# A change to a kernel

A Trainium2 kernel in Tile for eight cores. Each change is traced through the code before it is run; then its result is given, and at the end why.

## The inputs

From the reference program:

~~~python
D_MODEL = 1024
BATCH = 1
SEQ = 512
DEPTH = 1
CHUNK = 64
N_LEFT_CHUNKS = 8
BAND = (N_LEFT_CHUNKS + 1) * CHUNK
HEAD_DIM = 64
N_HEADS_A = 8
N_HEADS_B = 8
WIDTH_A = N_HEADS_A * HEAD_DIM
WIDTH_B = N_HEADS_B * HEAD_DIM
POOL_WINDOWS = (2, 4, 8, 16)
N_POOL_GROUPS = len(POOL_WINDOWS)
POOL_GROUP_DIM = D_MODEL // 8
WIDTH_C = N_POOL_GROUPS * POOL_GROUP_DIM
N_BRANCHES = 3
MAX_REL_DIST = 2 * CHUNK
REL_TABLE = MAX_REL_DIST + CHUNK
D_FF = 2816
CONV_WIDTH = 3
Q_BLOCK = 128
EPS = 1e-6
IN_SIZES = (WIDTH_A, WIDTH_A, WIDTH_A, WIDTH_B, WIDTH_B, WIDTH_B, WIDTH_C,
            N_BRANCHES * D_MODEL)
IN_COLS = sum(IN_SIZES)
IN_SPLITS = [int(v) for v in np.cumsum(IN_SIZES)[:-1]]
kernel_name = "hybrid_chunk_causal_gated_branches"
_drawn_inputs = setup_float32
def setup_float32(seed: int = 0) -> dict:
    key = jax.random.key(0)
    ks = jax.random.split(key, 20)
    f32 = jnp.float32
    n = lambda k, shape, s: jax.random.normal(k, shape, f32) * s
    L = DEPTH
    return {
        "x": n(ks[0], (BATCH, SEQ, D_MODEL), 1.0),
        "norm_mix": 1.0 + n(ks[1], (L, D_MODEL), 0.05),
        "w_in": n(ks[2], (L, D_MODEL, IN_COLS), D_MODEL ** -0.5),
        "b_gate": n(ks[3], (L, N_BRANCHES * D_MODEL), 0.1),
        "q_norm_a": 1.0 + n(ks[4], (L, HEAD_DIM), 0.05),
        "k_norm_a": 1.0 + n(ks[5], (L, HEAD_DIM), 0.05),
        "rel_bias_a": n(ks[6], (L, N_HEADS_A, REL_TABLE), 0.5),
        "w_pool": n(ks[7], (L, N_POOL_GROUPS, POOL_GROUP_DIM, POOL_GROUP_DIM), POOL_GROUP_DIM ** -0.5),
        "pool_scale": 1.0 + n(ks[8], (L, WIDTH_C), 0.1),
        "w_branch_a": n(ks[9], (L, WIDTH_A, D_MODEL), WIDTH_A ** -0.5),
        "w_branch_b": n(ks[10], (L, WIDTH_B, D_MODEL), WIDTH_B ** -0.5),
        "w_branch_c": n(ks[11], (L, WIDTH_C, D_MODEL), WIDTH_C ** -0.5),
        "w_out": n(ks[12], (L, D_MODEL, D_MODEL), D_MODEL ** -0.5),
        "norm_ffn": 1.0 + n(ks[13], (L, D_MODEL), 0.05),
        "w_up": n(ks[14], (L, D_MODEL, 2 * D_FF), D_MODEL ** -0.5),
        "conv_w": n(ks[15], (L, CONV_WIDTH, 2 * D_FF), CONV_WIDTH ** -0.5),
        "conv_b": n(ks[16], (L, 2 * D_FF), 0.02),
        "w_down": n(ks[17], (L, D_FF, D_MODEL), D_FF ** -0.5),
    }
def setup_float32(seed=0):
    import zlib
    import numpy as np
    out = dict(_drawn_inputs(seed))
    spreads = {}
    factors = {'q_norm_a': 8.0, 'k_norm_a': 8.0, 'conv_b': 4.229}
    for name, (base, spread) in spreads.items():
        noise = np.random.default_rng([zlib.crc32(name.encode()), seed]).standard_normal(out[name].shape)
        drawn = base * np.exp(spread * noise) if base else spread * noise
        out[name] = __import__('jax').numpy.asarray(drawn.astype(out[name].dtype))
    for name, factor in factors.items():
        out[name] = (out[name] * factor).astype(out[name].dtype)
    return out
def setup_inputs():
    return {k: jnp.asarray(v).astype(jnp.bfloat16) for k, v in setup_float32(0).items()}
~~~

## The kernel

This version passes the check below.

~~~python
import contextlib
import ml_dtypes
import numpy as np
import concourse.bass as bass
from concourse import mybir
from concourse.replica_groups import get_cc_xor_peer_info
AF = mybir.ActivationFunctionType
ALU = mybir.AluOpType
AX = mybir.AxisListType
BF = mybir.dt.bfloat16
FH = mybir.dt.float16
F32 = mybir.dt.float32
ALL = ("core_a", "core_b", "hbm")
G = [list(range(8))]
S = 512
D = 1024
EPS = 1e-6
FT = ((0, 128), (128, 128), (256, 96))
def input_shard_spec():
    return {
        "rel_bias_a": (None, ALL, None),
        "b_gate": (None, ALL),
        "pool_scale": (None, ALL),
        "w_down": (None, None, ALL),
    }
def _consts():
    n = np.arange(128)
    eye = (n[:, None] == n[None, :]).astype(np.float32)
    anti = (n[:, None] == 127 - n[None, :]).astype(np.float32)
    tri = np.where(n[:, None] >= n[None, :], -8.0, 0.0)
    strict = np.where(n[:, None] >= n[None, :], -1e30, 0.0)
    chunk = np.where((n[:, None] < 64) & (n[None, :] >= 64), -1e30, 0.0)
    return eye.astype(ml_dtypes.bfloat16), np.concatenate([anti, tri, strict, chunk], 1).astype(ml_dtypes.bfloat16)
def _bands():
    out = np.zeros((8, 128, 384), np.float32)
    t = np.arange(128)
    for c in range(8):
        win = (2, 4, 8, 16)[c // 2]
        for blk, first in ((0, True), (1, False)):
            cnt = np.minimum(t + 1, win) if first else np.full(128, win)
            inside = (t[:, None] <= t[None, :]) & (t[:, None] > t[None, :] - win)
            out[c, :, blk * 128:(blk + 1) * 128] = inside / cnt[None, :] - np.eye(128)
        out[c, :, 256:384] = ((t[:, None] - 128) > t[None, :] - win) / win
    return out.astype(np.float16)
def kernel(tc, ins, outs):
    nc = tc.nc
    out = outs[0]
    pid = nc.partition_id()
    eye, csts = _consts()
    eye_d = nc.inline_tensor(eye, "kc_eye")
    cst_d = nc.inline_tensor(csts, "kc_consts")
    band_d = nc.inline_tensor(_bands(), "kc_bands")
    ET = mybir.EngineType
    def mm(o, l, r, start=True, stop=True):
        return nc.tensor.matmul(o, l, r, start=start, stop=stop)
    with tc.sbuf_pool(name="sb", bufs=1) as sb, tc.psum_pool(name="ps", bufs=4) as psp, \
            tc.tile_pool(name="dr", bufs=1, space=bass.MemoryType.DRAM) as dr, \
            tc.sbuf_pool(name="wk", bufs=2) as wk, \
            tc.manual_schedule(engines={ET.PE, ET.Activation, ET.DVE, ET.SP, ET.Pool}):
        def pg(shape, dt=F32):
            return psp.tile(shape, dt, name="bank_g", tag="g")
        def pz(shape, dt=F32):
            return psp.tile(shape, dt, name="bank_z", tag="z")
        x = ins["x"]
        w_in = ins["w_in"][0].rearrange("(t p) c -> p t c", p=128)
        nc.scalar.preload_act_table_set("natural_log_exp_and_others")
        xt = sb.tile([128, 4, D], BF, name="xt", tag="big0")
        rows1 = sb.tile([8, 128], BF, name="rows1")
        idb = sb.tile([128, 128], BF, name="idb")
        cst = sb.tile([128, 512], BF, name="cst")
        band = sb.tile([128, 384], FH, name="band")
        wqkv = sb.tile([128, 8, 3, 2, 64], BF, name="wqkv")
        wu = sb.tile([128, 8, 128], BF, name="wu")
        wg = sb.tile([128, 8, 384], BF, name="wg")
        erow = sb.tile([1, 192], BF, name="erow")
        erel = sb.tile([1, 512], FH, name="erel")
        rows = sb.tile([128, 128], BF, name="rows")
        ext = dr.tile([1, 512], FH, name="ext")
        hk = sb.tile([128, 256], FH, name="hk")
        wp = sb.tile([128, 128], BF, name="wp")
        crow = sb.tile([128, 352], BF, name="crow")
        xo = sb.tile([128, D], BF, name="xo")
        def ldw(xx):
            for br in range(2):
                nc.sync.dma_start(out=wqkv[:, :, xx, br, :],
                                  in_=w_in[:, :, bass.ds(pid * 64 + (br * 1536 + xx * 512), 64)])
        nc.gpsimd.dma_start(out=rows1[:], in_=ins["norm_mix"][0].rearrange("(t p) -> t p", p=128))
        nc.gpsimd.dma_start(out=erow[:], in_=ins["rel_bias_a"][0])
        nc.gpsimd.memset(rows[:], 0.0)
        nc.gpsimd.dma_start(out=rows[0:1, 0:64], in_=ins["q_norm_a"][:, :])
        nc.gpsimd.dma_start(out=rows[1:2, 0:64], in_=ins["k_norm_a"][:, :])
        nc.gpsimd.dma_start(out=rows[2:3, 0:64], in_=ins["pool_scale"][:, :])
        nc.gpsimd.dma_start(out=rows[3:6, :], in_=ins["b_gate"][0].rearrange("(t p) -> t p", p=128))
        nc.gpsimd.dma_start(out=rows[6:14, :], in_=ins["norm_ffn"][0].rearrange("(t p) -> t p", p=128))
        nc.gpsimd.memset(erel[:], 0.0)
        nc.gpsimd.tensor_tensor(erel[0:1, 64:256], erow[:], erow[0:1, 191:192].broadcast_to([1, 192]), ALU.subtract)
        nc.gpsimd.dma_start(out=ext[:], in_=erel[:])
        fin = [sb.tile([128, 8, 128], BF, name=f"fin{b}") for b in range(4)]
        def ldx(i):
            nc.sync.dma_start(out=xt[:, i, :], in_=x[0, 128 * i:128 * (i + 1), :])
        ldx(0)
        nc.sync.dma_start(out=idb[:], in_=eye_d[:, :])
        for i in range(1, 4):
            ldx(i)
        ldw(0)
        ldw(1)
        nc.sync.dma_start(out=cst[:], in_=cst_d[:, :])
        ldw(2)
        nc.sync.dma_start(out=wu[:], in_=w_in[:, :, bass.ds((pid // 2) * 128 + 3072, 128)])
        e0 = ext[0:1, 0:256]
        nc.sync.dma_start(out=hk[:], in_=bass.AP(tensor=e0.tensor, offset=e0.offset, ap=[[1, 128], [1, 256]]))
        for h in range(2):
            nc.sync.dma_start(out=wg[:, 4 * h:4 * h + 4], in_=w_in[:, 4 * h:4 * h + 4, bass.ds(pid * 384 + 3584, 384)])
        nc.sync.dma_start(out=band[:], in_=band_d[bass.ds(pid, 1), :, :].rearrange("o p c -> p (o c)"))
        nc.sync.dma_start(out=wp[:, 0:64], in_=ins["w_pool"][0, bass.ds(pid // 2, 1), :, bass.ds((pid % 2) * 64, 64)]
                          .rearrange("o c e -> c (o e)"))
        fill = sb.tile([128, 640], BF, name="fill")
        nc.vector.memset(fill[:, 0:128], -8.0)
        nc.vector.memset(fill[:, 384:640], 1.0)
        eps = sb.tile([128, 1], F32, name="eps")
        nc.vector.memset(eps[:], EPS)
        nc.vector.memset(fill[:, 128:256], 0.0)
        nc.vector.memset(fill[0:64, 128:192], 1.0 / 64)
        nc.vector.memset(fill[64:128, 192:256], 1.0 / 64)
        nc.vector.memset(fill[:, 256:384], 1.0 / 1024)
        I = idb[:]
        J = cst[:, 0:128]
        TRI = cst[:, 128:256]
        STRICT = cst[:, 256:384]
        CHUNK = cst[:, 384:512]
        NEG8 = fill[:, 0:128]
        ON64 = fill[:, 128:256]
        ON1K = fill[:, 256:384]
        ONE = fill[:, 384:640]
        def warm(n, cols=512):
            for _ in range(n):
                wps = pg([128, 512])
                mm(wps[:, 0:cols], fill[:, 0:128], fill[:, 0:cols])
        warm(3)
        hT = sb.tile([128, 8, S], FH, name="hT", tag="big1")
        qps = pg([128, S])
        kps = pg([128, S])
        ss = sb.tile([128, 4], F32, name="ss")
        rs = sb.tile([128, 4], F32, name="rs")
        rhl = sb.tile([128, 4], FH, name="rhl")
        rbs = sb.tile([128, S], F32, name="rbs")
        vec1 = sb.tile([128, 8], F32, name="vec1")
        tps = {}
        def stage_a(i):
            junk = wk.tile([128, D], BF, name="junk", bufs=1)
            nc.scalar.activation(junk[:], xt[:, i, :], AF.Square, scale=1.0 / 32, accum_out=ss[:, i:i + 1])
        def stage_t(i):
            tps[i] = [pz([128, 4, 128], BF) for _ in range(2)] if i == 0 else [pz([128, 8, 128], BF)]
            for k in range(8):
                t = tps[i][k // 4] if i == 0 else tps[i][0]
                nc.tensor.transpose(t[:, k % 4 if i == 0 else k, :], xt[:, i, 128 * k:128 * k + 128], I)
        def stage_e(i):
            n = 8 // len(tps[i])
            for j, t in enumerate(tps[i]):
                nc.vector.tensor_tensor(hT[:, n * j:n * j + n, 128 * i:128 * i + 128], t[:],
                                        vec1[:, n * j:n * j + n].unsqueeze(2).broadcast_to([128, n, 128]), ALU.mult)
        def stage_q(i, xx, dst):
            sl = slice(128 * i, 128 * i + 128)
            for k in range(8):
                mm(dst[:, sl], wqkv[:, k, xx], hT[:, k, sl], k == 0, k == 7)
        vp1 = pg([128, 8])
        mm(vp1[:], rows1[:], idb[0:8, 0:8])
        nc.vector.tensor_copy(vec1[:], vp1[:])
        for i in range(4):
            stage_a(i)
            stage_t(i)
            stage_e(i)
        nc.scalar.activation(rs[:], ss[:], AF.Ln, bias=eps[:])
        nc.scalar.activation(rs[:], rs[:], AF.Exp, scale=-0.5)
        qa = sb.tile([128, S], FH, name="qa")
        ka = sb.tile([128, S], FH, name="ka")
        nc.gpsimd.memset(wp[:, 64:128], 0.0)
        nc.gpsimd.memset(qa[64:128, :], 0.0)
        nc.gpsimd.memset(ka[64:128, :], 0.0)
        nc.gpsimd.tensor_copy(rhl[:], rs[:])
        nc.gpsimd.memset(crow[:], 0.0)
        nc.gpsimd.memset(xo[64:128, :], 0.0)
        for b in range(4):
            nc.gpsimd.memset(fin[b][:], 0.0)
        for i in range(3):
            stage_q(i, 0, qps)
        for i in range(2):
            stage_q(i, 1, kps)
        stage_q(3, 0, qps)
        rb = pg([128, S])
        for i in range(4):
            mm(rb[:, 128 * i:128 * i + 128], rhl[:, i:i + 1].broadcast_to([128, 128]), I)
        nc.scalar.copy(rbs[:], rb[:])
        for i in (2, 3):
            stage_q(i, 1, kps)
        qsc = sb.tile([128, S], FH, name="qsc")
        ksc = sb.tile([64, S], FH, name="ksc")
        kz = sb.tile([128, S], FH, name="kz")
        nc.gpsimd.memset(kz[0:64, :], 0.0)
        nc.vector.tensor_tensor(qsc[:], qps[:], rbs[:], ALU.mult)
        nc.vector.tensor_tensor(kz[64:128], kps[64:128], rbs[64:128], ALU.mult)
        nc.vector.tensor_tensor(ksc[:], kps[0:64], rbs[0:64], ALU.mult)
        vp = pz([128, 16])
        mm(vp[:], rows[:], I[:, 0:16])
        vec = sb.tile([128, 16], F32, name="vec")
        nc.vector.tensor_copy(vec[:], vp[:])
        gffn = vec[:, 6:14]
        nbg = sb.tile([128, 3], F32, name="nbg")
        nc.gpsimd.tensor_scalar_mul(nbg[:], vec[:, 3:6], 0.5)
        psc = sb.tile([64, 1], F32, name="psc")
        nc.gpsimd.tensor_scalar_mul(psc[:], vec[0:64, 2:3], 0.5)
        gq = sb.tile([64, 1], F32, name="gq")
        nc.gpsimd.tensor_scalar_mul(gq[:], vec[0:64, 0:1], 0.125)
        gk = vec[0:64, 1:2]
        wb = []
        for n, nm in enumerate(("w_branch_c", "w_branch_b", "w_branch_a")):
            t = sb.tile([128, 4, D], BF, name=f"wb{n}")
            src = ins[nm][0].rearrange("(p j) d -> p j d", j=4)
            for h in range(2):
                nc.sync.dma_start(out=t[:, 2 * h:2 * h + 2], in_=src[:, 2 * h:2 * h + 2])
            wb.append(t)
        nc.sync.dma_start(out=xo[0:64], in_=x[0, bass.ds(pid * 64, 64), :])
        nc.sync.dma_start(out=crow[0:6, :],
                          in_=ins["conv_w"][0].rearrange("j (h c) -> h j c", h=2)[:, :, bass.ds(pid * 352, 352)])
        nc.sync.dma_start(out=crow[6:8, :],
                          in_=ins["conv_b"][0].rearrange("(h c) -> h c", h=2)[:, bass.ds(pid * 352, 352)])
        wo = sb.tile([128, 8, D], BF, name="wo")
        for h in range(4):
            nc.sync.dma_start(out=wo[:, 2 * h:2 * h + 2, :],
                              in_=ins["w_out"][0, 256 * h:256 * h + 256, :].rearrange("(t p) d -> p t d", p=128))
        w_up = ins["w_up"][0].rearrange("(t p) c -> p t c", p=128)
        sq = sb.tile([128, S], BF, name="sq")
        rr = sb.tile([128, S], F32, name="rr")
        zs, zc, sp, ws = {}, {}, {}, {}
        def W(j):
            return S - 128 * j
        def z_mm(j):
            mm(zs[j][:, 0:W(j)], kz[:, 128 * j:128 * j + 128], qsc[:, 128 * j:S], True, False)
        def z_mask(j, last):
            mm(zs[j][:, 0:128], I, STRICT, False, last)
        def b_z(js):
            for j in js:
                zs[j] = pz([128, S])
                z_mm(j)
            for j in js:
                z_mask(j, True)
        def b_min(j):
            zc[j] = wk.tile([128, S], F32, name="zc", tag="f32w", bufs=5)
            nc.vector.tensor_scalar_min(zc[j][:, 0:W(j)], zs[j][:, 0:W(j)], 320.0)
        def b_e(j):
            nc.scalar.activation(zc[j][:, 0:W(j)], zc[j][:, 0:W(j)], AF.Exp, scale=0.125)
        def b_l(j):
            nc.scalar.activation(zc[j][:, 0:W(j)], zc[j][:, 0:W(j)], AF.Ln, bias=1.0)
        def b_sp(j):
            sp[j] = sb.tile([128, S], BF, name=f"sp{j}")
            nc.vector.scalar_tensor_tensor(sp[j][:, 0:W(j)], zs[j][:, 0:W(j)], 0.125, zc[j][:, 0:W(j)],
                                           ALU.mult, ALU.max)
        def b_c(j):
            z_mask(j, False)
            mm(zs[j][:, 0:W(j)], TRI, sp[j][:, 0:W(j)], False, j == 3)
            for jj in range(j + 1, 4):
                mm(zs[j][:, 128 * (jj - j):W(j)], NEG8, sp[jj][:, 0:W(jj)], False, jj == 3)
        def b_w(j):
            ws[j] = sb.tile([128, S], BF, name=f"w{j}")
            nc.scalar.activation(ws[j][:, 0:W(j)], zs[j][:, 0:W(j)], AF.Exp, scale=0.125)
        st, pm, pts = {}, {}, {}
        def a_s(i):
            n = 128 * (i + 1)
            st[i] = pg([128, S])
            s_ = st[i]
            mm(s_[:, 0:n], qa[:, 128 * i:128 * i + 128], ka[:, 0:n], True, False)
            mm(s_[:, 128 * i:n], hk[:, 0:128], J, False, False)
            if i > 0:
                mm(s_[:, 128 * (i - 1):128 * i], hk[:, 128:256], J, False, False)
            mm(s_[:, 128 * i + 64:n], I, CHUNK[:, 64:128], False, True)
        nms, sms = {}, {}
        def a_max(i):
            nms[i] = wk.tile([128, 1], F32, name="nm", bufs=4)
            nc.vector.tensor_reduce(nms[i][:], st[i][:, 0:128 * (i + 1)], AX.X, ALU.max, negate=True)
        def a_exp(i):
            n = 128 * (i + 1)
            pm[i] = wk.tile([128, S], BF, name="p", bufs=4)
            sms[i] = wk.tile([128, 1], F32, name="sm", bufs=4)
            nc.scalar.activation(pm[i][:, 0:n], st[i][:, 0:n], AF.Exp, bias=nms[i][:], accum_out=sms[i][:])
        def a_nrm(i):
            n = 128 * (i + 1)
            nc.vector.reciprocal(sms[i][:], sms[i][:])
            nc.vector.tensor_scalar_mul(pm[i][:, 0:n], pm[i][:, 0:n], sms[i][:])
        def a_t(i, pool, copy):
            pt = pool([128, 4, 128], BF)
            for j in range(i + 1):
                nc.tensor.transpose(pt[:, j, :], pm[i][:, 128 * j:128 * j + 128], I)
            pts[i] = wk.tile([128, 4, 128], BF, name="pts", bufs=4)
            copy(pts[i][:, 0:i + 1], pt[:, 0:i + 1])
        def a_pv(i):
            for j in range(i + 1):
                mm(oap[:, 128 * i:128 * i + 128], vv[:, j, :], pts[i][:, j, :], j == 0, j == i)
        gt = sb.tile([128, 3, S], BF, name="gt")
        gps = {}
        def g_mm(b, k0, k1):
            if k0 == 0:
                gps[b] = pg([128, S])
            for k in range(k0, k1):
                mm(gps[b][:], wg[:, k, 128 * b:128 * b + 128], hT[:, k, :], k == 0, k == 7)
        gsc = sb.tile([128, 3, S], FH, name="gsc")
        def g_r(b):
            nc.vector.tensor_tensor(gsc[:, b, :], gps[b][:], rbs[:], ALU.mult)
        def g_t(b):
            nc.scalar.activation(gt[:, b, :], gsc[:, b, :], AF.Tanh, scale=0.5, bias=nbg[:, b:b + 1])
        def xchg(dst, src, stream, **kw):
            with tc.collective(replica_groups=G, shared_outs=[dst], sems=1, stream=stream) as cc:
                (recv,) = cc.sems
                inc = cc.remote_dma_broadcast_einops(dst, src, remote_sem=recv, **kw)
                cc.wait_inc(recv, inc, acquire=[dst])
        vv = sb.tile([128, 4, 128], BF, name="vv")
        uu = sb.tile([128, 4, 128], BF, name="uu")
        def v_mm(ps, i, w):
            sl = slice(128 * i, 128 * i + 128)
            for k in range(8):
                mm(ps[:, i, :], hT[:, k, sl], w(k), k == 0, k == 7)
        def v_w(k):
            return wqkv[:, k, 2]
        def u_w(k):
            return wu[:, k, :]
        oc = sb.tile([64, S], BF, name="oc")
        oa = sb.tile([64, S], BF, name="oa")
        ob = sb.tile([128, S], BF, name="ob")
        pl = sb.tile([128, S], BF, name="pl")
        gr = sb.tile([128, 8, 3, 64], BF, name="gr")
        okt = [sb.tile([128, 4, 64], BF, name=f"okt{n}") for n in range(3)]
        class Sends:
            def __init__(self, dsts, stream):
                self.stack = contextlib.ExitStack()
                self.cc = self.stack.enter_context(
                    tc.collective(replica_groups=G, shared_outs=dsts, sems=len(dsts) + 1, stream=stream))
                self.srcs = []
            def send(self, dst, src, **kw):
                cc = self.cc
                sem = cc.sems[len(self.srcs)]
                inc = cc.remote_dma_broadcast_einops(dst, src, remote_sem=sem, local_sem=cc.sems[-1], **kw)
                cc.wait_inc(sem, inc, acquire=[dst])
                self.srcs.append(src)
            def close(self):
                n = len(self.srcs) * nc.gpsimd.remote_dma_broadcast_local_sem_inc
                self.cc.wait_inc(self.cc.sems[-1], n, acquire_for_writing=self.srcs, block_collective=True)
                self.stack.close()
        x2b = sb.tile([128, 8, 64], BF, name="x2b")
        h2c = sb.tile([128, 4, S + 2], FH, name="h2c")
        nc.gpsimd.memset(h2c[:, :, 0:2], 0.0)
        us = [sb.tile([128, S + 2], FH, name=f"us{n}") for n in range(2)]
        for n in range(2):
            nc.gpsimd.memset(us[n][:, 0:2], 0.0)
        h2f = [sb.tile([128, 4, S + 2], FH, name=f"h2p{h}") for h in range(2)]
        for h in range(2):
            nc.gpsimd.memset(h2f[h][:, :, 0:2], 0.0)
        h2p = [t[:, :, 2:S + 2] for t in h2f]
        r2a = sb.tile([128, 8, 64], FH, name="r2a")
        x2r = sb.tile([128, 8, 64], BF, name="x2r")
        mid = Sends([o[:] for o in okt] + [gr[:, :, 0:2], gr[:, :, 2],
                                           h2p[0][:, 0:1], h2p[0][:, 1:2], h2p[0][:, 2:4], h2p[1][:, 0:2], h2p[1][:, 2:4], r2a[:], x2r[:]], "m")
        def o_send(n, o):
            mid.send(okt[n][:], o.rearrange("p (c s) -> p c s", c=8), rearrange="R (p j) S s -> S (R p) j s",
                     sizes={"p": 16})
        vps = pg([128, 4, 128])
        nc.scalar.activation(sq[0:64, :], qsc[0:64, :], AF.Square)
        nc.scalar.activation(sq[64:128, :], ksc[0:64, :], AF.Square)
        v_mm(vps, 0, v_w)
        v_mm(vps, 1, v_w)
        b_z((3, 2, 1, 0))
        sps = pg([128, S])
        mm(sps[:], ON64, sq[:])
        v_mm(vps, 2, v_w)
        v_mm(vps, 3, v_w)
        ups = pg([128, 4, 128])
        for i in range(4):
            v_mm(ups, i, u_w)
        b_min(3)
        b_min(2)
        b_min(1)
        b_min(0)
        nc.scalar.activation(rr[:], sps[:], AF.Ln, bias=eps[:])
        nc.scalar.activation(rr[:], rr[:], AF.Exp, scale=-0.5)
        b_e(3)
        b_e(2)
        b_l(3)
        b_l(2)
        nc.vector.scalar_tensor_tensor(qa[0:64, :], qsc[0:64, :], gq[:], rr[0:64, :], ALU.mult, ALU.mult)
        nc.vector.scalar_tensor_tensor(ka[0:64, :], ksc[0:64, :], gk, rr[64:128, :], ALU.mult, ALU.mult)
        b_e(1)
        b_e(0)
        b_l(1)
        b_l(0)
        for i in range(4):
            nc.vector.tensor_scalar_mul(vv[:, i, :], vps[:, i, :], rs[:, i:i + 1])
        b_sp(3)
        b_sp(2)
        a_s(3)
        a_s(2)
        a_max(3)
        a_max(2)
        g_mm(0, 0, 4)
        z_mm(3)
        z_mm(2)
        b_c(3)
        b_c(2)
        a_exp(3)
        a_exp(2)
        b_sp(1)
        b_sp(0)
        for i in range(4):
            nc.scalar.activation(uu[:, i, :], ups[:, i, :], AF.Copy, scale=rs[:, i:i + 1])
        a_s(1)
        a_s(0)
        g_mm(0, 4, 8)
        z_mm(1)
        z_mm(0)
        b_c(1)
        b_c(0)
        a_max(1)
        a_max(0)
        b_w(3)
        b_w(2)
        a_exp(1)
        a_exp(0)
        b_w(1)
        b_w(0)
        g_r(0)
        a_nrm(3)
        a_nrm(2)
        a_nrm(1)
        a_nrm(0)
        nc.scalar.preload_act_table_set("silu_and_others")
        g_t(0)
        g_mm(1, 0, 8)
        g_r(1)
        g_t(1)
        ops_ = pz([128, S])
        for j in range(4):
            mm(ops_[:, 128 * j:S], vv[:, j, :], ws[j][:, 0:W(j)], j == 0, j == 3)
        nc.vector.tensor_scalar_mul(ob[64:128], ops_[64:128], 0.5)
        o_send(1, ob[64:128])
        mid.send(gr[:, :, 0:2], gt[:, 0:2].rearrange("p b (c s) -> p b c s", c=8), rearrange="R p b S s -> S p R b s")
        pp = pg([128, S])
        for i in range(4):
            sl = slice(128 * i, 128 * i + 128)
            mm(pp[:, sl], uu[:, i, :], band[:, 0:128] if i == 0 else band[:, 128:256], True, i == 0)
            if i:
                mm(pp[:, sl], uu[:, i - 1, :], band[:, 256:384], False, True)
        nc.scalar.copy(pl[:], pp[:])
        cv = sb.tile([128, 3, 8], F32, name="cv")
        FS = (slice(0, 256, 2), slice(1, 256, 2), slice(256, 352))
        for i, (o, n) in enumerate(FT):
            cp = pz([128, 8])
            mm(cp[0:n, :], crow[:, FS[i]], I[:, 0:8])
            nc.scalar.copy(cv[0:n, i, :], cp[0:n, :])
        wug = sb.tile([128, 8, 352], BF, name="wug")
        wuv = sb.tile([128, 8, 352], BF, name="wuv")
        def ldu(w_, c0, h):
            hs_ = slice(4 * h, 4 * h + 4)
            nc.gpsimd.memset(w_[0:1, hs_, 0:1], 0.0)
            nc.sync.dma_start(out=w_[:, hs_], in_=w_up[:, hs_, bass.ds(pid * 352 + c0, 352)])
        g_mm(2, 0, 4)
        mp = pg([128, S])
        mm(mp[:], wp[:], pl[:])
        nc.vector.tensor_scalar_mul(oc[:], mp[0:64], psc[:])
        o_send(0, oc[:])
        ldu(wug, 0, 0)
        a_t(0, pg, nc.scalar.copy)
        a_t(1, pg, nc.scalar.copy)
        a_t(2, pz, nc.vector.tensor_copy)
        a_t(3, pz, nc.vector.tensor_copy)
        g_mm(2, 4, 8)
        g_r(2)
        g_t(2)
        mid.send(gr[:, :, 2], gt[:, 2].rearrange("p (c s) -> p c s", c=8), rearrange="R p S s -> S p R s")
        oap = psp.tile([128, S], F32, name="oap", tag="z")
        for i in range(4):
            a_pv(i)
        nc.vector.tensor_scalar_mul(oa[:], oap[0:64], 0.5)
        o_send(2, oa[:])
        ldu(wug, 0, 1)
        ldu(wuv, 2816, 0)
        ldu(wuv, 2816, 1)
        gv = gr[:].rearrange("p r b s -> p (r b) s")
        ys = {}
        def y_mm(n, t0, t1):
            y = pg([128, t1 - t0, 64])
            for t in range(t0, t1):
                for j in range(4):
                    mm(y[:, t - t0, :], wb[n][:, j, 128 * t:128 * t + 128], okt[n][:, j, :], j == 0, j == 3)
            return y
        x2q = []
        def xo_mm(q):
            x2q.append(pz([128, 2, 64]))
            for t in range(2):
                c0 = 256 * q + 128 * t
                mm(x2q[q][:, t, :], xo[:, c0:c0 + 128], I[:, 0:64], t == 0, False)
        for q in range(3):
            xo_mm(q)
        parts = {}
        for n, b in ((1, 1), (0, 2)):
            y = [y_mm(n, 0, 8)] if n == 1 else [y_mm(n, 0, 4), y_mm(n, 4, 8)]
            m_ = sb.tile([128, 8, 64], BF, name=f"m{n}")
            parts[n] = m_
            ys[n] = y
            if n == 1:
                xo_mm(3)
        mt = sb.tile([128, 8, 64], BF, name="mt")
        m_ = sb.tile([128, 8, 64], BF, name="m2")
        lo, hi = slice(0, 4), slice(4, 8)
        ya = {h: y_mm(2, h.start, h.stop) for h in (lo, hi)}
        def gate_mul(dst, n, b, h, y):
            nc.vector.scalar_tensor_tensor(dst[:, h], gv[:, 8 * b + h.start:8 * b + h.stop, :], 1.0, y, ALU.add, ALU.mult)
        P, Q = parts[1], parts[0]
        gate_mul(P, 1, 1, lo, ys[1][0][:, lo])
        gate_mul(Q, 0, 2, lo, ys[0][0][:])
        gate_mul(P, 1, 1, hi, ys[1][0][:, hi])
        nc.vector.tensor_tensor(P[:, lo], P[:, lo], Q[:, lo], ALU.add)
        gate_mul(m_, 2, 0, lo, ya[lo][:])
        nc.vector.tensor_tensor(mt[:, lo], P[:, lo], m_[:, lo], ALU.add)
        gate_mul(Q, 0, 2, hi, ys[0][1][:])
        gate_mul(m_, 2, 0, hi, ya[hi][:])
        nc.vector.tensor_tensor(P[:, hi], P[:, hi], Q[:, hi], ALU.add)
        nc.vector.tensor_tensor(mt[:, hi], P[:, hi], m_[:, hi], ALU.add)
        for k0 in (0, 4):
            for q in range(4):
                for t in range(2):
                    c0 = 256 * q + 128 * t
                    for k in range(k0, k0 + 4):
                        mm(x2q[q][:, t, :], wo[:, k, c0:c0 + 128], mt[:, k, :], False, k == 7 and t == 1)
        sq2 = sb.tile([128, 8, 64], BF, name="sq2")
        nc.scalar.preload_act_table_set("natural_log_exp_and_others")
        for q in range(4):
            x2g = sb.tile([128, 2, 64], FH, name=f"x2g{q}")
            gf = gffn[:, 2 * q:2 * q + 2].unsqueeze(2).broadcast_to([128, 2, 64])
            nc.vector.tensor_tensor(x2g[:], x2q[q][:], gf, ALU.mult)
            for a, b in ((0, 1), (1, 2)) if q == 0 else ((0, 2),):
                c0 = 2 * (q % 2)
                mid.send(h2p[q // 2][:, c0 + a:c0 + b].rearrange("p t (c s) -> p t c s", c=8), x2g[:, a:b],
                        repeat="R p t s -> S p t R s")
            nc.scalar.activation(sq2[:, 2 * q:2 * q + 2], x2q[q][:], AF.Square)
        s2 = pg([128, 64])
        for t in range(8):
            mm(s2[:], ON1K, sq2[:, t, :], t == 0, t == 7)
        r2 = sb.tile([128, 64], F32, name="r2")
        r2b = sb.tile([128, 64], FH, name="r2b")
        nc.scalar.activation(r2[:], s2[:], AF.Ln, bias=eps[:])
        nc.scalar.activation(r2b[:], r2[:], AF.Exp, scale=-0.5)
        mid.send(r2a[:], r2b[:], repeat="R p s -> S p R s")
        for q in range(4):
            nc.scalar.copy(x2b[:, 2 * q:2 * q + 2], x2q[q][:])
        nc.scalar.preload_act_table_set("silu_and_others")
        mid.send(x2r[:], x2b[:], rearrange="R p S s -> S p R s")
        wdx = sb.tile([128, 8, 3, 2, 64], BF, name="wdx", tag="wqkv")
        wdx = wdx[:].rearrange("p t x b c -> p (t x b c)")
        wd = wdx[:, 0:2048].rearrange("p (r i c) -> p r i c", r=8, i=2)
        wd2 = wdx[:, 2048:2816].rearrange("p (j c) -> p j c", j=6)
        wdv = ins["w_down"][0].rearrange("(r f) c -> r f c", f=352)
        wdt = (wd[:, :, 0, :], wd[:, :, 1, :], wd2)
        nc.gpsimd.memset(wdx[:, 0:2816:128], 0.0)
        nc.sync.dma_start(out=wdx[:, 0:2048].rearrange("p (r c) -> p r c", r=8),
                          in_=wdv[:, 0:256, :].rearrange("r (p i) c -> p r (i c)", i=2))
        for r in range(8):
            nc.sync.dma_start(out=wdx[16 * r:16 * r + 16, 2048:2816],
                              in_=wdv[r, 256:352, :].rearrange("(p j) c -> p (j c)", j=6))
        mid.close()
        r2v = r2a[:].rearrange("p r s -> p (r s)")
        ag0 = sb.tile([128, 2, 8, 256], BF, name="ag0", tag="big0")
        ag1 = sb.tile([128, 2, 8, 256], BF, name="ag1", tag="big1")
        ag2 = sb.tile([128, 2, 6, 256], BF, name="ag2", tag="wb0")
        agh = {(i, h): t[:, h] for i, t in enumerate((ag0, ag1, ag2)) for h in range(2)}
        ac = Sends(list(agh.values()) + [f[:] for f in fin], "a")
        fo = [sb.tile([128, 128], BF, name=f"fo{b}") for b in range(4)]
        def up0():
            up = [pg([128, S]) for _ in range(2)]
            for k in range(8):
                for wt, u in zip((wug, wuv), up):
                    mm(u[:], wt[:, k, FS[0]], h2p[k // 4][:, k % 4, :], k == 0, k == 7)
            return up
        h2z = [h2f[0], h2c]
        def scale(h, h0):
            eng = nc.gpsimd if h and h0 else nc.vector
            eng.tensor_tensor(h2z[h][:, :, h0 + 2:h0 + 258], h2p[h][:, :, h0:h0 + 256],
                              r2v[:, h0:h0 + 256].unsqueeze(1).broadcast_to([128, 4, 256]), ALU.mult)
        def evac0(h0):
            for u, p in zip(us, up):
                nc.vector.tensor_tensor(u[:, h0 + 2:h0 + 258], p[:, h0:h0 + 256], r2v[:, h0:h0 + 256], ALU.mult)
        def upx(i, s0, pool):
            n = FT[i][1]
            pair = []
            for wt in (wug, wuv):
                u = pool([128, S])
                for k in range(8):
                    mm(u[0:n, 0:258], wt[:, k, FS[i]], h2z[k // 4][:, k % 4, s0:s0 + 258], k == 0, k == 7)
                pair.append(u)
            return pair
        def work(name, dt=FH, bufs=2):
            return wk.tile([128, 256], dt, name=name, bufs=bufs)
        class Glu:
            def __init__(self, i, pair, dst):
                self.i, self.pair, self.dst, self.n = i, pair, dst, FT[i][1]
                self.c, self.cf = {}, {}
            def w(self, half, j):
                return cv[0:self.n, self.i, 3 * half + j:3 * half + j + 1]
            def b(self, half):
                return cv[0:self.n, self.i, 6 + half:7 + half]
            def a(self, half, j):
                return self.pair[half][:, j:j + 256]
            def base(self, half):
                self.c[half] = work(f"c{half}")
                nc.scalar.activation(self.c[half][0:self.n], self.a(half, 2), AF.Identity, scale=self.w(half, 2),
                                     bias=self.b(half))
            def gate_act(self):
                self.base(0)
                self.t1 = work("ta0")
                nc.scalar.activation(self.t1[0:self.n], self.a(0, 1), AF.Copy, scale=self.w(0, 1))
            def gate_dve(self, eng):
                n = self.n
                t0, cf = work("tb0"), work("cf0")
                nc.vector.scalar_tensor_tensor(t0[0:n], self.a(0, 0), self.w(0, 0), self.t1[0:n], ALU.mult, ALU.add)
                eng.tensor_tensor(cf[0:n], t0[0:n], self.c[0][0:n], ALU.add)
                self.cf[0] = cf
            def silu(self):
                self.sg = work("sg")
                nc.scalar.activation(self.sg[0:self.n], self.cf[0][0:self.n], AF.Silu)
            def pool_base(self):
                self.c[1] = work("c1")
                nc.gpsimd.tensor_scalar(self.c[1][0:self.n], self.a(1, 2), self.w(1, 2), self.b(1), ALU.mult, ALU.add)
            def val(self):
                n = self.n
                t0, cf = work("tb1"), work("cf1")
                nc.vector.scalar_tensor_tensor(t0[0:n], self.a(1, 1), self.w(1, 1), self.c[1][0:n], ALU.mult, ALU.add)
                nc.vector.scalar_tensor_tensor(cf[0:n], self.a(1, 0), self.w(1, 0), t0[0:n], ALU.mult, ALU.add)
                self.cf[1] = cf
            def out(self):
                n = self.n
                act = work("act", BF, 6)
                nc.vector.tensor_tensor(act[0:n], self.sg[0:n], self.cf[1][0:n], ALU.mult)
                if self.i == 2:
                    ac.send(self.dst, act[0:n], repeat="R (p j) s -> S (R p) j s", sizes={"p": 16})
                else:
                    ac.send(self.dst, act[0:n], repeat="R p s -> S p R s")
        def down(i, b, last=None):
            for r in range(6 if i == 2 else 8):
                a_ = agh[i, b // 2][:, r, 128 * (b % 2):128 * (b % 2) + 128]
                mm(dps[b][:], a_, wdt[i][:, r, :], False, last is not None and r == 5)
            if last:
                last(fo[b][:], dps[b][:])
        up = up0()
        scale(0, 0)
        scale(0, 256)
        scale(1, 0)
        evac0(0)
        gl = [Glu(0, [u[:, 256 * h:256 * h + 258] for u in us], agh[0, h]) for h in range(2)]
        gl[0].pool_base()
        scale(1, 256)
        evac0(256)
        for g in gl:
            g.gate_act()
        gl[1].pool_base()
        gl[0].gate_dve(nc.vector)
        gl[0].silu()
        gl[0].val()
        gl[1].gate_dve(nc.vector)
        gl[0].out()
        gl[1].val()
        dps = []
        def dp(b, pool):
            dps.append(pool([128, 128]))
            mm(dps[b][:], x2r[:].rearrange("p r s -> p (r s)")[:, 128 * b:128 * b + 128], I, True, False)
            down(0, b)
        for i, h, pool in ((1, 0, pg), (2, 0, pz), (1, 1, pz), (2, 1, pg)):
            n = FT[i][1]
            pair = upx(i, 256 * h, pool)
            if (i, h) == (1, 1):
                dp(0, pg)
                dp(1, pg)
            g = Glu(i, [u[0:n, 0:258] for u in pair], agh[i, h])
            prev = gl[-1]
            g.gate_act()
            prev.silu()
            g.base(1)
            g.gate_dve(nc.vector if (i, h) == (2, 1) else nc.gpsimd)
            prev.out()
            g.val()
            gl.append(g)
        gl[-1].silu()
        cc = ac.cc
        fsem = cc.sems[6:10]
        def p2p(blocks):
            for arm in tc.SwitchCoreId([ET.Pool]):
                chip = arm.logical - arm.logical % 8
                rank = arm.logical % 8
                peer = get_cc_xor_peer_info(arm.logical, rank, node_id_4=arm.node_id_4)
                for b in blocks:
                    cc.remote_dma(fin[b][:, rank, :], fo[b][:], remote_sem=fsem[b], pid=peer.peer_pid,
                                  routing_id=peer.peer_routing_id, dma_engine_mask=peer.peer_dma_mask)
                if rank == 0:
                    total = 0
                    for r in range(8):
                        m = get_cc_xor_peer_info(chip + r, r, node_id_4=arm.node_id_4).peer_dma_mask
                        total += bin(m).count("1")
                    for b in blocks:
                        cc.wait_inc(fsem[b], total, acquire=[fin[b][:]])
        for b in (0, 1):
            down(1, b)
        for b in (0, 1):
            down(2, b, nc.scalar.copy)
        p2p((0, 1))
        gl[-1].out()
        dp(2, pz)
        dp(3, pz)
        for b in (2, 3):
            down(1, b)
        for b in (2, 3):
            down(2, b, nc.vector.tensor_copy)
        p2p((2, 3))
        ac.close()
        for b in range(4):
            nc.sync.dma_start(out=out[0, 128 * b:128 * b + 128, :], in_=fin[b][:].rearrange("p r d -> p (r d)"))
~~~

## The check

Each version is built for the chip and then run in the instruction-level simulator with its race detector on. The run must end, and the outputs must be finite and agree with the reference within bounds. A version can fail by a data race, a semaphore race, a deadlock, NaN or inf, wrong values, a read of memory that it has not written, or a refusal by the build. The simulator fills memory that was never written with NaN and refuses most reads of bytes that still belong to an earlier tile. Tile gives a tile its slot at its first write; tiles of one tag take their slots in the order in which the code first writes them, while other ready work may be reordered; a deadlock over slots is found when the kernel is built.

## Change 1, to the kernel above

~~~diff
--- before.py
+++ after.py
@@ -3,7 +3,6 @@
 import numpy as np
 import concourse.bass as bass
 from concourse import mybir
-from concourse.replica_groups import get_cc_xor_peer_info
 AF = mybir.ActivationFunctionType
 ALU = mybir.AluOpType
 AX = mybir.AxisListType
@@ -356,8 +355,13 @@
         h2p = [t[:, :, 2:S + 2] for t in h2f]
         r2a = sb.tile([128, 8, 64], FH, name="r2a")
         x2r = sb.tile([128, 8, 64], BF, name="x2r")
+        ag0 = sb.tile([128, 2, 8, 256], BF, name="ag0", tag="big0")
+        ag1 = sb.tile([128, 2, 8, 256], BF, name="ag1", tag="big1")
+        ag2 = sb.tile([128, 2, 6, 256], BF, name="ag2", tag="wb0")
+        agh = {(i, h): t[:, h] for i, t in enumerate((ag0, ag1, ag2)) for h in range(2)}
         mid = Sends([o[:] for o in okt] + [gr[:, :, 0:2], gr[:, :, 2],
-                                           h2p[0][:, 0:1], h2p[0][:, 1:2], h2p[0][:, 2:4], h2p[1][:, 0:2], h2p[1][:, 2:4], r2a[:], x2r[:]], "m")
+                                           h2p[0][:, 0:1], h2p[0][:, 1:2], h2p[0][:, 2:4], h2p[1][:, 0:2], h2p[1][:, 2:4], r2a[:], x2r[:],
+                                           *agh.values(), *[f[:] for f in fin]], "m")
         def o_send(n, o):
             mid.send(okt[n][:], o.rearrange("p (c s) -> p c s", c=8), rearrange="R (p j) S s -> S (R p) j s",
                      sizes={"p": 16})
@@ -563,13 +567,7 @@
         for r in range(8):
             nc.sync.dma_start(out=wdx[16 * r:16 * r + 16, 2048:2816],
                               in_=wdv[r, 256:352, :].rearrange("(p j) c -> p (j c)", j=6))
-        mid.close()
         r2v = r2a[:].rearrange("p r s -> p (r s)")
-        ag0 = sb.tile([128, 2, 8, 256], BF, name="ag0", tag="big0")
-        ag1 = sb.tile([128, 2, 8, 256], BF, name="ag1", tag="big1")
-        ag2 = sb.tile([128, 2, 6, 256], BF, name="ag2", tag="wb0")
-        agh = {(i, h): t[:, h] for i, t in enumerate((ag0, ag1, ag2)) for h in range(2)}
-        ac = Sends(list(agh.values()) + [f[:] for f in fin], "a")
         fo = [sb.tile([128, 128], BF, name=f"fo{b}") for b in range(4)]
         def up0():
             up = [pg([128, S]) for _ in range(2)]
@@ -579,7 +577,7 @@
             return up
         h2z = [h2f[0], h2c]
         def scale(h, h0):
-            eng = nc.gpsimd if h and h0 else nc.vector
+            eng = nc.gpsimd if h0 else nc.vector
             eng.tensor_tensor(h2z[h][:, :, h0 + 2:h0 + 258], h2p[h][:, :, h0:h0 + 256],
                               r2v[:, h0:h0 + 256].unsqueeze(1).broadcast_to([128, 4, 256]), ALU.mult)
         def evac0(h0):
@@ -626,20 +624,27 @@
             def pool_base(self):
                 self.c[1] = work("c1")
                 nc.gpsimd.tensor_scalar(self.c[1][0:self.n], self.a(1, 2), self.w(1, 2), self.b(1), ALU.mult, ALU.add)
+            def tap1(self):
+                self.v1 = work("ta1")
+                nc.scalar.activation(self.v1[0:self.n], self.a(1, 1), AF.Copy, scale=self.w(1, 1))
             def val(self):
                 n = self.n
                 t0, cf = work("tb1"), work("cf1")
-                nc.vector.scalar_tensor_tensor(t0[0:n], self.a(1, 1), self.w(1, 1), self.c[1][0:n], ALU.mult, ALU.add)
-                nc.vector.scalar_tensor_tensor(cf[0:n], self.a(1, 0), self.w(1, 0), t0[0:n], ALU.mult, ALU.add)
+                if self.i == 0:
+                    nc.vector.scalar_tensor_tensor(t0[0:n], self.a(1, 1), self.w(1, 1), self.c[1][0:n], ALU.mult, ALU.add)
+                    nc.vector.scalar_tensor_tensor(cf[0:n], self.a(1, 0), self.w(1, 0), t0[0:n], ALU.mult, ALU.add)
+                else:
+                    nc.vector.scalar_tensor_tensor(t0[0:n], self.a(1, 0), self.w(1, 0), self.v1[0:n], ALU.mult, ALU.add)
+                    nc.vector.tensor_tensor(cf[0:n], t0[0:n], self.c[1][0:n], ALU.add)
                 self.cf[1] = cf
             def out(self):
                 n = self.n
                 act = work("act", BF, 6)
                 nc.vector.tensor_tensor(act[0:n], self.sg[0:n], self.cf[1][0:n], ALU.mult)
                 if self.i == 2:
-                    ac.send(self.dst, act[0:n], repeat="R (p j) s -> S (R p) j s", sizes={"p": 16})
+                    mid.send(self.dst, act[0:n], repeat="R (p j) s -> S (R p) j s", sizes={"p": 16})
                 else:
-                    ac.send(self.dst, act[0:n], repeat="R p s -> S p R s")
+                    mid.send(self.dst, act[0:n], repeat="R p s -> S p R s")
         def down(i, b, last=None):
             for r in range(6 if i == 2 else 8):
                 a_ = agh[i, b // 2][:, r, 128 * (b % 2):128 * (b % 2) + 128]
@@ -648,12 +653,12 @@
                 last(fo[b][:], dps[b][:])
         up = up0()
         scale(0, 0)
+        scale(1, 0)
+        scale(1, 256)
         scale(0, 256)
-        scale(1, 0)
         evac0(0)
         gl = [Glu(0, [u[:, 256 * h:256 * h + 258] for u in us], agh[0, h]) for h in range(2)]
         gl[0].pool_base()
-        scale(1, 256)
         evac0(256)
         for g in gl:
             g.gate_act()
@@ -680,41 +685,28 @@
             g.gate_act()
             prev.silu()
             g.base(1)
+            g.tap1()
             g.gate_dve(nc.vector if (i, h) == (2, 1) else nc.gpsimd)
             prev.out()
             g.val()
             gl.append(g)
         gl[-1].silu()
-        cc = ac.cc
-        fsem = cc.sems[6:10]
-        def p2p(blocks):
-            for arm in tc.SwitchCoreId([ET.Pool]):
-                chip = arm.logical - arm.logical % 8
-                rank = arm.logical % 8
-                peer = get_cc_xor_peer_info(arm.logical, rank, node_id_4=arm.node_id_4)
-                for b in blocks:
-                    cc.remote_dma(fin[b][:, rank, :], fo[b][:], remote_sem=fsem[b], pid=peer.peer_pid,
-                                  routing_id=peer.peer_routing_id, dma_engine_mask=peer.peer_dma_mask)
-                if rank == 0:
-                    total = 0
-                    for r in range(8):
-                        m = get_cc_xor_peer_info(chip + r, r, node_id_4=arm.node_id_4).peer_dma_mask
-                        total += bin(m).count("1")
-                    for b in blocks:
-                        cc.wait_inc(fsem[b], total, acquire=[fin[b][:]])
+        def fin_send(b):
+            mid.send(fin[b][:], fo[b][:], repeat="R p d -> S p R d")
         for b in (0, 1):
             down(1, b)
         for b in (0, 1):
             down(2, b, nc.scalar.copy)
-        p2p((0, 1))
+        fin_send(0)
         gl[-1].out()
+        fin_send(1)
         dp(2, pz)
         dp(3, pz)
         for b in (2, 3):
             down(1, b)
         for b in (2, 3):
             down(2, b, nc.vector.tensor_copy)
-        p2p((2, 3))
-        ac.close()
+            fin_send(b)
+        mid.close()
         for b in range(4):
             nc.sync.dma_start(out=out[0, 128 * b:128 * b + 128, :], in_=fin[b][:].rearrange("p r d -> p (r d)"))
~~~

### Trace

1. The hunks, in order.
- The import of `get_cc_xor_peer_info` goes.
- `ag0` (tag `big0`), `ag1` (tag `big1`), `ag2` (tag `wb0`) and `agh` move up to before `mid`. The six `agh` views and four `fin` tiles join the `shared_outs` of `mid`.
- `mid.close()` after the `wdx` loads and the second collective `ac` go.
- `scale` uses Pool for every `h0=256`.
- `tap1` is new (tag `ta1`), and `val` takes another path for i of 1 and 2.
- `out` sends through `mid`.
- The `scale` calls are reordered.
- `g.tap1()` enters the loop.
- `p2p` becomes `fin_send`, and `mid.close()` stands at the end.

2. Names. `get_cc_xor_peer_info` was used only in `p2p`, which is gone. `ac` and `cc.sems[6:10]` have no remaining use. `fin` is built before the xt loads, so `f[:]` exists when `mid` opens. The names close.

3. Semaphore count. The old list is 3 `okt` + 2 `gr` + 5 `h2p` + `r2a` + `x2r` = 12. Adding 6 + 4 gives 22 destinations and `sems=23`. The sends are 3 `o_send`, 2 `gr`, 5 `h2p`, `r2a` and `x2r` = 12, then 6 `out` and 4 `fin_send`: 22. `cc.sems[len(self.srcs)]` runs from 0 to 21 and `cc.sems[-1]` is index 22, so no receive semaphore is used twice or doubles as the local one. The core has 256, of which some are reserved. This closes.

4. Final exchange. `fo[b]` is [128,128] and `fin[b]` is [128,8,128]; `"R p d -> S p R d"` has the same form as the `act` send `"R p s -> S p R s"`. Each core's block lands at index R of every core's `fin[b]`. `wait_inc(sem, inc, acquire=[dst])` in `send` replaces the switch's counted waits. `fin` was zeroed before `mid` opened. `fin_send(0)` and `fin_send(1)` follow `down(2, b, nc.scalar.copy)`, which writes `fo[b]`; `fin_send(2)` and `fin_send(3)` follow the vector copies. This closes.

5. `scale` on Pool. The operands are `h2z`, `h2p` and `r2v`, all SBUF, so the rule that GpSimd cannot touch PSUM is kept. For h=0 the write is in place: column `h0+2` of `h2f[0]` is column `h0` of `h2p[0]`, so input and output are the same bytes, element for element. `up0` reads unscaled `h2p[0]` and stands earlier; Tile orders the write behind those reads. `upx` reads `h2z` columns s0 to s0+257, covered by the two halves and the zeroed columns 0:2. No value changes.

6. `tap1` and `val`. For i=1, n=128: `v1 = a(1,1)*w(1,1)`, then `t0 = a(1,0)*w(1,0) + v1`, then `cf = t0 + c[1]`, with `c[1]` from `g.base(1)`. The sum is the same three taps plus bias. For i=0 the old path remains, and `c[1]` comes from `pool_base`. ACT may read the PSUM pair, and `scalar_tensor_tensor` has one PSUM tensor input. `ta1` with two buffers holds 2 × 512 B = 1 KiB per partition; each is read by `val` in the same trip. Trips 1, 2 and 4 write `v1` before `val`, so this closes.

7. `act` has 6 buffers and `out` runs six times: (0,0), (0,1), (1,0), (2,0), (1,1), (2,1). No slot is needed again before `mid.close()`. The other sources, `oc`, `ob`, `oa`, `gt`, `x2g0` to `x2g3`, `r2b`, `x2b` and `fo`, have their own slots and are not rewritten after being sent. Delaying the local wait does not block any writer. This closes.

8. Aliased destinations. Question: can `mid` offer `ag0`, `ag1` and `ag2` to the other cores when it opens? The earlier owners are `xt = sb.tile(... tag="big0")`, `hT = sb.tile(... tag="big1")` and `wb0`, made by `name=f"wb{n}"` with n=0. `sb` has `bufs=1`, so each tag has a single slot.

At the line of `mid`:
- `xt` has already had its four stages of reads coded.
- `hT` is still to be read by `v_mm`, `g_mm(0)`, `g_mm(1)` and `g_mm(2)`.
- `wb0`, the `w_branch_c` tile, is still to be read by `y_mm(0, 0, 4)` and `y_mm(0, 4, 8)`.

9. What those reads depend on. `y_mm(0, ...)` is `mm(y..., wb[0][:, j, ...], okt[0][:, j, :], ...)`. `okt[0]` is filled only by `o_send(0, oc[:])`, that is `mid.send(okt[0][:], ...)` from all eight cores, with `cc.wait_inc(sem, inc, acquire=[dst])` before the read.

So the last read of the `wb0` slot's old tile needs traffic of `mid` itself. `ag2` can own that slot only after that read.

10. What the opening of `mid` needs. The `shared_outs` are buffers that other cores write. A core may send into a peer only once that peer's buffer is free, which is why a collective has ready signals that its peers wait for.

In the passing code `ac`, which names the `ag` tiles, opens after all the `y_mm` calls and after `mid.close()`; the old destinations of `mid` have no shared tag. Every destination of `mid` was therefore free at its opening.

After the change, `mid`'s readiness covers `ag2`. The chain is: `mid` ready on a core → slot `wb0` released by `w_branch_c` → `y_mm(0)` done → `okt[0]` received → peers have sent `okt[0]` → `mid` ready. This is a cycle, and it is the same on every core and every schedule.

11. Could readiness be taken per destination, at the send into `agh[2, 0]`? Then `ag2` would be needed only after the `y_mm` calls and the cycle would vanish. The body of `tc.collective` is left out. The printed class gives one list to one `with` and passes no later readiness for a single output; `acquire` in `wait_inc` is the receiving side. The printed lines favour one readiness for the whole list.

12. `ag1` has a milder form. `hT`'s last reads, `g_mm(2, 4, 8)`, depend on local PE work; in PE order `y_mm` comes later. Under `manual_schedule` each engine keeps code order. `mid` opens in code before the `mid.send` calls on Pool, and a Pool wait there for `hT` would also hold up the later Pool memset in `ldu`. PE's `g_mm(2)` reads `wg` and `hT` and its bank from `pg`, whose earlier users are emptied by ACT and DVE, so this alone need only delay. `ag0` closes, since `xt` ends with `stage_t(3)`. Only `wb0` forms the certain cycle.

13. Alternative outcome. If readiness did not wait for the old tile, a peer's `act` write could meet `w_branch_c`. A peer reaches its `act` sends only after receiving data of `h2p` and `r2a` from every core, and each core sends those after its own `y_mm` calls. Data dependence would then protect the bytes, which is the path on which the change passes.

14. Weighing. The arithmetic, shapes, semaphore indices and source lifetimes close. The fault ranked first is the self-dependence of `mid`: `ag2` in the slot of `wb0`, whose last reader waits for `mid`'s own `okt[0]`. The forecast is a deadlock over that slot, most likely found at the build. The remaining doubt is the unprinted handling of readiness per output.

Verdict before the run: it deadlocks (chance of passing: 17 in 100).

### Result

The version deadlocked.

~~~text
concourse.bass_interp.DeadlockException: Deadlock detected!
Tile ag2_387 (needed by I-389, InstRemoteDMABroadcastHostgenTriggerAnt from kernel.py::333) is waiting for a slot of tag 'wb0' of pool 'sb' (bufs=1); all of that tag's slots are held by wb0_341.
If the tiles on a line above must be live at the same time, raise bufs= for their tag or give some of them another tag.
Core 0, ins I-390, InstRegisterAlu from kernel.py::333 deadlocked waiting for instruction I-389, InstRemoteDMABroadcastHostgenTriggerAnt from kernel.py::333 to start in instruction I-390
Core 0, ins I-611, InstRemoteDMABroadcastHostgenTriggerAnt from kernel.py::339 deadlocked waiting for instruction I-389, InstRemoteDMABroadcastHostgenTriggerAnt from kernel.py::333 to complete in instruction I-611
Core 0, ins I-611, InstRemoteDMABroadcastHostgenTriggerAnt from kernel.py::339 deadlocked waiting for instruction I-390, InstRegisterAlu from kernel.py::333 to start in instruction I-611
Core 0, ins I-612, InstRemoteWaitInc from kernel.py::340 deadlocked waiting for instruction I-611, InstRemoteDMABroadcastHostgenTriggerAnt from kernel.py::339 to complete in instruction I-612
Core 0, ins I-612, InstRemoteWaitInc from kernel.py::340 deadlocked waiting for instruction I-389, InstRemoteDMABroadcastHostgenTriggerAnt from kernel.py::333 to start in instruction I-612
Core 0, ins I-613, InstRemoteDMABroadcastHostgenTriggerAnt from kernel.py::339 deadlocked waiting for instruction I-612, InstRemoteWaitInc from kernel.py::340 to start in instruction I-613
Core 0, ins I-614, InstRemoteWaitInc from kernel.py::340 deadlocked waiting for instruction I-389, InstRemoteDMABroadcastHostgenTriggerAnt from kernel.py::333 to complete in instruction I-614
Core 0, ins I-614, InstRemoteWaitInc from kernel.py::340 deadlocked waiting for instru
~~~

## Trying a fix

Steps 9 and 10 found it: I-389, `mid`'s trigger at line 333, waits for `ag2_387` in the slot `wb0_341` holds; send I-611 and wait I-612 likely stand for that cycle's middle. The message is cut. `ag2` needs a slot with no old reader behind `mid`; dropping its tag supplies one.

~~~diff
--- before.py
+++ after.py
@@ -358,5 +358,5 @@
         ag0 = sb.tile([128, 2, 8, 256], BF, name="ag0", tag="big0")
         ag1 = sb.tile([128, 2, 8, 256], BF, name="ag1", tag="big1")
-        ag2 = sb.tile([128, 2, 6, 256], BF, name="ag2", tag="wb0")
+        ag2 = sb.tile([128, 2, 6, 256], BF, name="ag2")
         agh = {(i, h): t[:, h] for i, t in enumerate((ag0, ag1, ag2)) for h in range(2)}
         mid = Sends([o[:] for o in okt] + [gr[:, :, 0:2], gr[:, :, 2],
~~~

`ag2` gets a slot of its own, so `mid` no longer waits for `y_mm(0, ...)`. It costs 6144 bytes per partition; counted tiles come to about 194000, so roughly 200000 of about 212,800 are used. `big0` and `big1` keep old tiles whose last reads need no `mid` traffic, and the message lists neither. The doubt left is the 23 semaphores of one collective and the in-place `scale` while `mid` is open. A pass is likely. Chance of passing: 77 in 100.

The patched version passed the check.

The patched version passed in the simulator and was not run on a chip. The patch cures the fault for the check and keeps the whole change. It gives up the shared slot, 6144 bytes per partition. The pass bears out that `big0` and `big1` may stay shared; I-611 and I-612, the first send and wait that the message lists, fit `o_send(1, ob[64:128])`, the first send in the code. The `okt[0]` send of the cycle comes later and lies outside the printed part of the message, so the try's reading of those two stays an inference. Untested: `tag="wg"`, whose old tile is as large and is last read in `g_mm(2, 4, 8)`.

## Why change 1 failed

A collective's ready signal waits until every output it names has its slot, so no old tile in such a slot may have a last reader that needs that collective's own data. The rule of one slot per tag comes from `bufs=1`, and the early need of `ag2` from the message. Before the change `ac` named the `ag` tiles and opened after the `y_mm` calls and `mid.close()`, which kept `mid` free of that need.

On a chip. The build stops while the instructions are being ordered, so no program exists and nothing reaches a chip.

The trace in hindsight. The forecast was right, and by the right cause: steps 8 to 10 decided it. Step 12 also holds: the patched version passed with `ag0` and `ag1` still in `big0` and `big1`. Step 6's "Trips 1, 2 and 4" leaves out the third trip; `g.tap1()` stands in the loop body, so all four trips write `v1` before `val`, and its conclusion stands. Step 13's alternative, readiness without waiting, is settled by the message: it waits. Step 11 was a guess on left-out lines; the result supports it. Recounts of 22 sends and 23 semaphores hold.

To carry over. When a collective is opened earlier or takes over another's outputs, check for each output whose tag is shared that the old tile's last reader needs no data sent through that same collective, and, where Pool keeps code order, no other Pool work that stands after the opening.
